# A change to a kernel

A Trainium2 kernel in raw Bass. Each change is traced through the code before it is run; then its result is given, and at the end why.

## The inputs

From the reference program:

~~~python
D_MODEL = 1024
BATCH = 1
SEQ = 256
DEPTH = 2
DEC_BATCH = 8
DEC_SEQ = 8
PAST_LEN = 2048
PAGE_SIZE = 128
POOL_GROUPS = 4
POOL_GROUP_DIM = 128
POOL_WIDTH = POOL_GROUPS * POOL_GROUP_DIM
POOL_WINDOWS = (2, 4, 8, 16)
POOL_BUF = max(POOL_WINDOWS) - 1
POOL_OUT_GROUP = D_MODEL // POOL_GROUPS
CONV_WIDTH = 512
CONV_KERNEL = 31
CONV_BUF = CONV_KERNEL - 1
DN_HEADS = 4
DN_DK = 128
DN_DV = 128
DN_QK = DN_HEADS * DN_DK
DN_V = DN_HEADS * DN_DV
QKV_WIDTH = 2 * DN_QK + DN_V
SHORT_KERNEL = 4
SHORT_BUF = SHORT_KERNEL - 1
CHUNK = 64
N_BRANCH = 3
POOL_OFF = 0
CONV_A_OFF = POOL_OFF + POOL_WIDTH
CONV_B_OFF = CONV_A_OFF + CONV_WIDTH
QKV_OFF = CONV_B_OFF + CONV_WIDTH
Z_OFF = QKV_OFF + QKV_WIDTH
DNA_OFF = Z_OFF + DN_V
DNB_OFF = DNA_OFF + DN_HEADS
GATE_OFF = DNB_OFF + DN_HEADS
IN_COLS = GATE_OFF + N_BRANCH * D_MODEL
D_FF = 2816
N_EXPERTS = 8
TOP_K = 2
D_FF_EXPERT = 1408
N_DENSE = (DEPTH + 1) // 2
N_MOE = DEPTH // 2
DEEPNORM_ALPHA = (2 * DEPTH) ** 0.25
~~~

The reference program's inputs, by name, type and shape:

~~~text
x_prompt: float32 [1, 256, 1024]
x_sample: float32 [8, 8, 1024]
state_pool: float32 [2, 8, 15, 512]
state_conv: float32 [2, 8, 30, 512]
state_qkv_conv: float32 [2, 8, 3, 1536]
state_delta: float32 [2, 8, 4, 128, 128]
w_in: float32 [2, 1024, 6664]
w_pool: float32 [2, 4, 128, 256]
pool_scale: float32 [2, 1024]
w_dw: float32 [2, 31, 512]
b_dw: float32 [2, 512]
conv_ln_g: float32 [2, 512]
conv_ln_b: float32 [2, 512]
w_conv_out: float32 [2, 512, 1024]
w_short: float32 [2, 4, 1536]
a_log: float32 [2, 4]
dt_bias: float32 [2, 4]
dn_norm_g: float32 [2, 128]
w_dn_out: float32 [2, 512, 1024]
w_out: float32 [2, 1024, 1024]
ln1_g: float32 [2, 1024]
ln1_b: float32 [2, 1024]
ffn_wg: float32 [1, 1024, 2816]
ffn_wu: float32 [1, 1024, 2816]
ffn_wd: float32 [1, 2816, 1024]
w_router: float32 [1, 1024, 8]
b_router: float32 [1, 8]
moe_wg: float32 [1, 8, 1024, 1408]
moe_wu: float32 [1, 8, 1024, 1408]
moe_wd: float32 [1, 8, 1408, 1024]
ln2_g: float32 [2, 1024]
ln2_b: float32 [2, 1024]
~~~

## The kernel

This version passes the check below. Parts that the changes do not touch are left out, as marked.

~~~python
import numpy as np
DEPTH, D, SEQ, NSEQ, TS = 2, 1024, 256, 8, 8
T = SEQ + NSEQ * TS
KT = D // 128
H = 4
CK, SK_, PB = 31, 4, 15
CB, SB = CK - 1, SK_ - 1
FT = 11
NE = 8
CAP = 128
ALPHA = (2 * DEPTH) ** 0.25
CHUNK = 64
# ... lines 13 to 30 left out
MG, MU, MD = 8, 8, FT
MN = MG + MU + MD
# ... lines 33 to 35 left out
MPOOL = (3, 6, 9, 12, 19, 22, 25)
PAR = {}
# ... lines 38 to 43 left out
CON = {}
# ... lines 45 to 52 left out
def build(nc, io):
# ... lines 54 to 57 left out
    ALU, ACT, AX = mybir.AluOpType, mybir.ActivationFunctionType, mybir.AxisListType
    ctx = ExitStack()
    with ctx:
# ... lines 61 to 91 left out
        (qxp, qxs, qh, qT, kT, vT, Z, S, oT, tp, ts, TEMP) = lay(
            max(E1, E2), ("qxp", [128, 2, SB + SEQ], f32), ("qxs", [128, 2, NSEQ, SB + TS], f32),
            ("qh", [128, 12, NSEQ, SB], f32),
            ("qT", [128, H, T], f32), ("kT", [128, H, T], f32), ("vT", [128, H, T], f32), ("Z", [128, H, T], f32),
            ("S", [128, H, 128], f32), ("oT", [128, H, T], f32),
            ("tp", [128, 12, SB], f32), ("ts", [128, 12, NSEQ, SB], f32))
# ... lines 98 to 103 left out
        (vblk, _) = lay(E3 - size([1, 2, T]) - 4 * size([1, H, 128]), ("vblk", [64, NSEQ, 128], f32))
        (pw, _) = lay(max(E1, E2), ("pw", [128, 2, PB + SEQ], f32))
# ... lines 106 to 111 left out
        (gexp, _) = lay(HT, ("gexp", [128, NE, 128], f32))
# ... lines 113 to 115 left out
        (yh0, yl0, yh1, rk, rc, _) = lay(ACC + size([128, KT, T]), ("yh0", [128, D], f32r), ("yl0", [128, D], f32r),
                                         ("yh1", [128, D], f32r), ("rk", [128, 5, 3, NE], f32), ("rc", [128, 2, 3, NE, NE], f32))
        (yl1, _) = lay(SQAT, ("yl1", [128, D], f32r))
        assert size([1, D]) <= size([1, KT, NE]) + size([1, NE]) + size([1, 2, T]) + size([1, T])
        yh, yl = (yh0, yh1), (yl0, yl1)
        (sqx, _) = lay(sum(size(s) for s in ([1, NCON], [1, DEPTH, NPAR], [1, KT, T])), ("sqx", [128, KT, T], f32))
        XS = sum(size(s) for s in ([1, NCON], [1, DEPTH, NPAR], [1, KT, T]))
        (xeh, xel, xth, xtl, hTh, hTl, PT, Pm, E7) = lay(
            XS, ("xeh", [128, 2, KT, 2 * CAP], f32r), ("xel", [128, KT, 2 * CAP], f32r),
            ("xth", [128, 3, D], f32r), ("xtl", [128, 3, D], f32r),
            ("hTh", [128, FT, CAP], f32r), ("hTl", [128, FT, CAP], f32r),
            ("PT", [CAP, 2, T], f32r), ("Pm", [128, 2, 3, 2, CAP], f32r))
        assert E7 <= XS + 2 * size([1, KT, T]) + 12 * UNIT * 4
        PS = [ctx.enter_context(nc.psum_tensor(f"ps{i}", [128, 512], f32)) for i in range(8)]
        def sem(name):
            return ctx.enter_context(nc.semaphore(name))
        def C(name, rows=128):
            o, w = CON[name]
            return con[0:rows, o:o + w]
        def ones(rows=128, n=128):
            return C("ones", rows).broadcast_to([rows, n])
        def picked(i):
            o, _ = CON["pick"]
# ... lines 139 to 141 left out
        def P(l, name, i=0):
            o, _ = PAR[name]
            return par[:, l, o + i:o + i + 1]
        def over(ap, n):
            return ap.unsqueeze(1).broadcast_to([ap.shape[0], n, ap.shape[1]])
# ... lines 147 to 153 left out
        hist_zero, vch, ach = sem("hist_zero"), sem("vch"), sem("ach")
# ... lines 155 to 160 left out
        ln_std, ln_norm, aff_done, caff_done = sem("ln_std"), sem("ln_norm"), sem("aff_done"), sem("caff_done")
# ... lines 162 to 173 left out
        f_hhi, f_hlo, acc_init = sem("f_hhi"), sem("f_hlo"), sem("acc_init")
        rt_done, rt_top, rt_exp, gx_made, gb_done, gb_copied = (
            sem("rt_done"), sem("rt_top"), sem("rt_exp"), sem("gx_made"), sem("gb_done"), sem("gb_copied"))
        xsum, asum, fsum, acc_summed = sem("xsum"), sem("asum"), sem("fsum"), sem("acc_summed")
        ab_made, ab_moved, rt_made, rt_moved = sem("ab_made"), sem("ab_moved"), sem("rt_made"), sem("rt_moved")
        pos_done, flag_made, gate_made = sem("pos_done"), sem("flag_made"), sem("gate_made")
        xt_mm, xt_act, xt_dve = sem("xt_mm"), sem("xt_act"), sem("xt_dve")
        m_raw = [sem(f"m_raw{i}") for i in range(MRAW)]
        m_hi, m_lop, m_lod, m_done = sem("m_hi"), sem("m_lop"), sem("m_lod"), sem("m_done")
        m_p, m_pt, m_ptc, m_gs = sem("m_p"), sem("m_pt"), sem("m_ptc"), sem("m_gs")
        m_g, m_xea, m_xev = sem("m_g"), sem("m_xea"), sem("m_xev")
# ... lines 185 to 188 left out
        def rows(t):
            return 128 if t < 2 else 64
        def cols(t):
            return slice(128 * t, 128 * t + rows(t))
# ... lines 193 to 195 left out
        FIRST = [sum(len(groups_of(v)) for v in range(u)) for u in range(NU)]
# ... lines 197 to 199 left out
        def bank_free(eng, l, g):
            n = l * len(GROUPS) + g - 4
            if n >= 0:
                eng.wait_ge(*evicted(*divmod(n, len(GROUPS))))
# ... lines 204 to 244 left out
        def shifts(l, w):
            return 16 * l + 8 * (w - 1)
# ... lines 247 to 252 left out
        def tap_at(l, i, k):
            return (l * (4 - PTAP) + i - PTAP) * CK + k + 1
        def e_range(l):
            return (0, 2) if l == 0 else (2, 2 + NE)
# ... lines 257 to 269 stand in the diff
        STEPS = []
        def whole(u):
            return [("part", (u, p)) for p in range(4)] + [("unit", u)]
        for u in range(N_QKV):
# ... lines 274 to 328 left out
        def _(sp):
# ... lines 330 to 336 left out
            def load_experts(l):
                lo, hi = e_range(l)
                with sp.Fori(lo, hi) as e:
                    for i in range(FU):
                        sp.wait_ge(f_lo, e * FU + (i + 1))
                        k = KT if i < 2 * FT else FT
                        if l == 0:
                            o = i * UNIT if i < 2 * FT else 2 * FT * UNIT + (i - 2 * FT) * FUNIT
                            src = io["w_ffn"][bass.ds(e, 1), :, o:o + k * 128].rearrange("e p n -> p (e n)")
                            dst = fraw[:, i % 5, 0:k * 128]
                        else:
# ... lines 348 to 353 left out
                            dst = fraw[:, i % 5, 0:k * 128].rearrange("p (k n) -> p k n", n=128)
                        sp.dma_start(dst, src).then_inc(fraw_in[i % 5], 16)
            sp.dma_start(X[:, 0:4, :], io["x"][:, 0:4, :]).then_inc(xa_in, 16)
            for l in range(DEPTH):
                load_block(l, 0)
                if l == 0:
                    sp.dma_start(X[:, 4:8, :], io["x"][:, 4:8, :]).then_inc(xb_in, 16)
# ... lines 361 to 365 left out
                if l == 0:
                    for dst, src in ((con[:, :], io["con"]), (wrt[:, :, :], io["w_router"]), (brt[:, :], io["b_router"])):
                        sp.dma_start(dst, src).then_inc(con_in, 16)
                for dst, src in ((wab[:, :, :], io["w_ab"][l]), (cxs[:, :, :, :], io["st_conv"][l]),
                                 (pxs[:, :, :, :], io["st_pool"][l])):
                    sp.dma_start(dst, src).then_inc(state_in, 16)
                for b in range(2, NB):
                    load_block(l, b)
                    if b == (U_G + 20) // 2:
# ... lines 375 to 377 left out
                        for dst, src in ((io["o_conv_p"][l], cxp[:, :, SEQ:]), (io["o_conv_s"][l], cxs[:, :, :, :]),
                                         (io["o_pool_p"][l], pxp[:, :, SEQ:]), (io["o_pool_s"][l], pxs[:, :, :, :]),
                                         (io["o_qkv_p"][l], tp[:, :, :]), (io["o_qkv_s"][l], ts[:, :, :, :])):
                            sp.dma_start(dst, src).then_inc(out_done, 16)
# ... lines 382 to 396 left out
                else:
# ... lines 398 to 404 left out
                    with sp.If(overflow(sp)):
                        sp.wait_ge(m_acc, 4 * NE)
                        load_experts(l)
            for m in range(0, KT, 2):
                sp.wait_ge(aff_done, shifts(DEPTH, 1) - KT + m + 2)
# ... lines 410 to 412 left out
        def _(pool):
# ... lines 414 to 468 left out
        def _(act):
            steps = [0]
            def link(ins):
                steps[0] += 1
                ins.then_inc(ach, 1)
                act.wait_ge(ach, steps[0])
# ... lines 475 to 483 left out
            def unit(l, u):
# ... lines 485 to 487 left out
                bank = gbank(l, FIRST[u])
# ... lines 489 to 538 left out
            def tap(l, i, k):
# ... lines 540 to 545 left out
                dst = cacc[:, i, :] if k == 0 else G[:, 20 + n % 4, :]
# ... lines 547 to 557 left out
            def qact(l, i):
                dst = (qT, kT, vT)[i // 4][:, i % 4, :]
# ... lines 560 to 586 left out
            def ln(l, w):
# ... lines 588 to 599 left out
                if (l, w) == (DEPTH - 1, 2):
                    for m in range(k):
                        act.wait_ge(ln_norm, n0 + m + 1)
                        act.activation(X[:, m, :], X[:, m, :], ACT.Identity, bias=P(l, "ln2_b", m)).then_inc(aff_done, 1)
# ... lines 604 to 630 left out
            def dsplit(l):
                act.wait_ge(unit_done, l * NU + U_YP)
                for i in range(4):
                    act.wait_ge(d_made, l * 8 + 2 * i + 2)
                    act.activation(Xh[:, 4 + i, :], dif[:, i, :], ACT.Copy).then_inc(split_hi, 1)
            def csplit(l):
                for m in range(4):
                    act.wait_ge(csilu, l * 4 + m + 1)
                    act.activation(Xh[:, m, :], cacc[:, m, :], ACT.Copy, scale=0.5).then_inc(split_hi, 1)
            def delta(l, t, name):
# ... lines 641 to 653 left out
                elif name == "cv":
                    act.activation(std[:, :], b[:, 0:T], ACT.Sqrt, scale=1.0 / 512, bias=1e-5).then_inc(inc, 1)
                elif name == "rs":
                    act.activation(std[0:8, :], b[0:8, 0:T], ACT.Sqrt, scale=1.0 / 128, bias=1e-6).then_inc(inc, 1)
# ... lines 658 to 668 left out
                elif name == "NT":
                    act.activation(NT[0:r, :, 0:r], b4[0:r], ACT.Copy).then_inc(inc, 1)
                elif name == "u":
                    if t < 2:
                        act.activation(uu[:, :, :], b4, ACT.Copy).then_inc(inc, 1)
                    else:
                        act.activation(uu[:, :, 0:r], b4, ACT.Copy).then_inc(inc, 1)
                elif name == "w":
                    act.activation(wT[:, :, 0:r], b4, ACT.Copy).then_inc(inc, 1)
                elif name == "v":
                    act.activation(vn[0:r, :, :], b[0:r, :].rearrange("p (h n) -> p h n", h=H), ACT.Copy).then_inc(inc, 1)
# ... lines 680 to 691 left out
            def rms(l, h):
                act.wait_ge(o_made, l * 4 + h + 1)
                act.activation(Xh[:, 4 + h, :], oT[:, h, :], ACT.Copy).then_inc(split_hi, 1)
            def mix(l, m):
                act.wait_ge(mix_done, l * 8 + m + 1)
                act.activation(Mh[:, m, :], G[:, m, :], ACT.Copy).then_inc(split_hi, 1)
            def fhead(e, i):
# ... lines 699 to 701 left out
                act.activation(fh[:, i % 3, 0:w], fraw[:, i % 5, 0:w], ACT.Copy).then_inc(f_hi, 1)
            def ffn(l):
                lo, hi = e_range(l)
                def hhead(e, j):
# ... lines 706 to 709 left out
                    act.activation(Hh[:, j, :], hf[:, j % 2, :], ACT.Copy).then_inc(f_hhi, 1)
# ... lines 711 to 724 left out
                    fhead(lo, 0)
                    fhead(lo, 1)
                with act.Fori(lo, hi - 1) as e:
                    one(e)
                    fhead(e + 1, 0)
# ... lines 730 to 737 stand in the diff
                        act.wait_ge(gb_done, 2 * t + half + 1)
                        act.activation(gbc[:, 4 * half:4 * half + 4, cols(t)],
                                       PS[6 + half][:, :].rearrange("p (e n) -> p e n", e=4)[:, :, 0:rows(t)], ACT.Copy)\
                            .then_inc(gb_copied, 1)
            def mhead(n):
                w = mwidth(n % MN)
                act.wait_ge(*m_loaded(n))
                if n >= MS:
                    act.wait_ge(m_done, n - MS + 1)
# ... lines 747 to 753 stand in the diff
                mhead(2)
# ... lines 755 to 765 stand in the diff
                    act.activation(dst, PS[(7, 6, 0, 1)[n]][:, :].rearrange("p (k n) -> p k n", k=2), ACT.Copy)\
                        .then_inc(m_xea, 1)
                def y_head(e):
                    act.wait_ge(m_done, (e + 1) * MN)
                    if e >= 2:
                        act.wait_ge(m_sc, 8 * (e // 2))
                    for c in range(2):
                        act.activation(yh[e % 2][:, 512 * c:512 * c + 512], PS[6 + c][:, :], ACT.Copy, scale=gslot[:, e:e + 1])\
                            .then_inc(m_yhi, 1)
                for n in range(MT):
                    e, i = divmod(n, MN)
                    if i == 0 and e:
# ... lines 778 to 789 stand in the diff
                        act.wait_ge(m_pt, e // 2 + 1)
                        for j in range(2):
                            act.activation(PT[:, j, :], PS[3 + j][:, 0:T], ACT.Copy).then_inc(m_ptc, 1)
                    if i == MG + MU - 1:
                        if e < NE - 2:
                            gathered(e, 0)
                        for c in range(3):
                            k = min(4, FT - 4 * c)
                            act.wait_ge(m_t, e * 3 + (c + 1))
                            act.activation(hTh[:, 4 * c:4 * c + k, :],
                                           PS[3 + c][:, 0:128 * k].rearrange("p (k n) -> p k n", k=k), ACT.Copy)\
                                .then_inc(m_thi, 1)
                        if e < NE - 2:
                            gathered(e, 2)
                y_head(NE - 1)
            for m in range(KT):
                if m % 4 == 0:
                    act.wait_ge(xa_in if m < 4 else xb_in, 16)
                act.activation(Xh[:, m, :], X[:, m, :], ACT.Copy).then_inc(split_hi, 1)
                if m % 4 == 3:
                    head(m // 4)
            for l in range(DEPTH):
# ... lines 812 to 835 left out
                        rms(l, x)
                    elif kind == "mix":
                        mix(l, x)
                if l == 0:
                    ffn(l)
                else:
                    router(l)
                    experts()
                    with act.If(overflow(act)):
                        act.wait_ge(m_acc, 4 * NE)
                        for m in range(KT):
                            act.activation(Xh[:, m, :], X[:, m, :], ACT.Copy).then_inc(split_hi, 1)
                        gates_everywhere()
# ... lines 849 to 851 left out
        def _(pe):
# ... lines 853 to 856 left out
            def part(l, u, p):
# ... lines 858 to 862 left out
                if u < U_YP or u >= U_WO:
# ... lines 864 to 866 left out
                    for k in (2 * p, 2 * p + 1):
                        if u == 0:
                            pe.wait_ge(split_lo, x_split(l) - KT + k + 1)
# ... lines 870 to 902 left out
            def eight(w, bank, x_ready, made):
                for k in range(KT):
                    if x_ready:
                        pe.wait_ge(aff_done, x_ready + k + 1)
                    ins = pe.matmul(bank[0:8, 0:T], w[:, k, :], X[:, k, :], start=(k == 0), stop=(k == KT - 1))
                ins.then_inc(made, 1)
            def by_token(bank, done):
                for t in range(3):
                    ins = pe.transpose(bank[0:rows(t), 8 * t:8 * t + 8], std[0:8, cols(t)], C("ident", 8)[:, 0:8])
                ins.then_inc(done, 1)
# ... lines 913 to 919 left out
            def ln(l, w):
                k, n0 = 8, ln_at(l, w)
                if w == 1:
                    pe.wait_ge(*read(l, 2, "s31"))
                    pe.wait_ge(xsum, (l + 1) * (KT - 1))
# ... lines 925 to 927 left out
                pe.matmul(PS[6][:, 0:T], ones(), rstd[:, :], start=True, stop=True).then_inc(ln_sum, 1)
# ... lines 929 to 932 left out
            def delta(l, t, name):
# ... lines 934 to 1025 left out
                elif name in ("o0", "o1"):
# ... lines 1027 to 1031 left out
                    for h in heads:
                        ins = pe.matmul(out4(h, 128, 64), vn[q, h, :], aT[q, h, q], start=False, stop=(h == H - 1),
                                        skip_group_check=True)
# ... lines 1035 to 1047 left out
                elif name == "v":
                    pe.wait_ge(*read(l, t, "p"))
                    for h in heads:
                        ins = pe.transpose(out4(h, r, 128), uu[:, h, 0:r], C("ident"))
# ... lines 1052 to 1054 left out
                        ins = pe.matmul(out4(h, 128, 64), vn[0:64, h, :], aT[0:64, h, 0:64], start=True, stop=True)
                else:
                    h, half = int(name[1]), int(name[2])
                    if half == 0:
# ... lines 1059 to 1076 stand in the diff
                    for e in range(NE):
                        if e % 4 == 0 and t:
                            pe.wait_ge(gb_copied, 2 * t + e // 4 - 1)
                        ins = pe.matmul(PS[6 + e // 4][:, 128 * (e % 4):128 * (e % 4) + rows(t)], gexp[0:rows(t), e, :],
                                        C("ident", rows(t))[:, 0:rows(t)], start=True, stop=True)
# ... lines 1082 to 1096 stand in the diff
                        for t in range(3):
                            ins = pe.matmul(bank[:, 256 * k:256 * k + 256], src[0:rows(t), t, f:f + 128],
                                            Pm[0:rows(t), pair % 2, t, :, :].rearrange("p a n -> p (a n)"),
                                            start=(t == 0), stop=(t == 2))
                    ins.then_inc(m_g, 1)
                def gather_next(e, n):
                    gather(PS[(7, 6, 0, 1)[n]], xtl if e % 2 else xth, e // 2 + 1, n)
                def slots(e):
                    if e:
                        pe.wait_ge(m_tlo, 3 * e)
                    pe.wait_ge(m_p, e + 2)
# ... lines 1108 to 1121 left out
                def scatter(pair, m):
# ... lines 1123 to 1127 left out
                    c = slice(128 * m, 128 * m + 128)
# ... lines 1129 to 1133 left out
                def wide(n, banks, w, xh, xl, first, last):
                    pe.wait_ge(*m_rest(n))
                    for c in range(len(banks)):
                        v = min(512, w - 512 * c)
                        o = banks[c][:, 0:v]
                        s = slice(512 * c, 512 * c + v)
                        pe.matmul(o, xl, mh[:, n % MS, s], start=first, stop=False)
# ... lines 1141 to 1155 stand in the diff
                        pe.wait_ge(m_silu, e * 3)
# ... lines 1157 to 1169 stand in the diff
                                slots(e)
                        if k >= SCAT and e and e % 2 == 0:
                            scatter(e // 2 - 1, k - SCAT)
                    for k in range(SCAT, MU):
                        wide(e * MN + MG + k, PS[3:6], FUNIT, *fed(k), False, k == MU - 1)
                    if e < NE - 2:
                        pe.wait_ge(m_p, 2 * (e // 2) + 4)
# ... lines 1177 to 1186 left out
                    if e < NE - 2:
# ... lines 1188 to 1190 left out
                        pe.wait_ge(m_xea, XA0 + 2 * e + 1)
                        pe.wait_ge(m_xev, XV0 + 2 * e + 1)
# ... lines 1193 to 1251 left out
        def _(dve):
# ... lines 1253 to 1257 left out
            def link(ins):
                dve.wait_ge(vch, step(ins))
            def seqs(ap):
                return ap.rearrange("p (b t) -> p b t", b=NSEQ)
            def qconv(l, i):
                dst = (qT, kT, vT)[i // 4][:, i % 4, :]
# ... lines 1264 to 1281 left out
            def qact(l, i):
                dst = (qT, kT, vT)[i // 4][:, i % 4, :]
# ... lines 1284 to 1287 left out
            def glu(l, i):
# ... lines 1289 to 1291 left out
                dve.scalar_tensor_tensor(out=cxs[:, i, :, CB:], in0=seqs(std[:, SEQ:T]), scalar=1.0,
                                         in1=cxs[:, i, :, CB:], op0=ALU.add, op1=ALU.mult).then_inc(glu_done, 1)
            def z_silu(l, i):
                dve.wait_ge(*evicted(l, U_Z + i))
                dve.scalar_tensor_tensor(out=Z[:, i, :], in0=sq[:, i % 2, :], scalar=1.0, in1=Z[:, i, :],
                                         op0=ALU.add, op1=ALU.mult).then_inc(z_done, 1)
            def ab_part(l):
                a = PAR["dt"][0]
                dve.wait_ge(ab_copied, l + 1)
                dve.tensor_tensor(tmp3[:, 0, :, :], ab[:, :, 0:4], over(par[:, l, a:a + 4], 3), ALU.add).then_inc(ab_dve, 1)
# ... lines 1302 to 1399 left out
            def acc_start(l):
                dve.wait_ge(aff_done, shifts(l, 2))
                dve.tensor_scalar(acc[:, :, :], X[:, :, :], ALPHA, None, ALU.mult).then_inc(acc_init, 1)
# ... lines 1403 to 1426 left out
            def delta(l, t, name):
# ... lines 1428 to 1440 left out
                if name[0] == "n":
                    i = int(name[1])
                    dst = (qT if i < 4 else kT)[:, i % 4, :]
# ... lines 1444 to 1487 left out
                elif name == "A":
                    link(dve.tensor_tensor(decT[0:r, :, 0:r], decT[0:r, :, 0:r], over(C("cum_" + p, r), H), ALU.mult))
                    dve.wait_ge(*read(l, 0, "n3"))
                    dst = eg[:, :, :] if t < 2 else wT[:, :, 64:128]
# ... lines 1492 to 1496 left out
                    link(dve.tensor_tensor(XX[0:r, :, 0:r], XX[0:r, :, 0:r], over(C("ident", r)[:, 0:r], H), ALU.add))
                    dve.wait_ge(*read(l, t, "NT"))
                    link(dve.tensor_tensor(YY[0:r, :, 0:r], NT[0:r, :, 0:r], lev(0, "lev0t"), ALU.mult))
                    dve.tensor_tensor(YY[0:r, :, 0:r], YY[0:r, :, 0:r], over(C("ident", r)[:, 0:r], H), ALU.add)\
# ... lines 1501 to 1503 left out
                elif name[0] in "xy":
# ... lines 1505 to 1510 left out
                    dve.tensor_tensor(m[0:r, :, 0:r], m[0:r, :, 0:r], b4[0:r], ALU.add).then_inc(inc, 1)
                elif name in ("p0", "p1"):
                    q = slice(64 * int(name[1]), 64 * int(name[1]) + 64)
                    dve.wait_ge(*read(l, t, "u"))
                    dve.tensor_tensor(vn[q, :, :], uu[q, :, :], b4[q], ALU.subtract).then_inc(inc, 1)
# ... lines 1516 to 1522 left out
                elif name == "p":
# ... lines 1524 to 1527 left out
                    dve.tensor_tensor(at[0], at[0], both[:, :, :, 0, :], ALU.subtract).then_inc(inc, 1)
                elif name == "o":
                    dve.wait_ge(*read(l, t, "p"))
                    dve.tensor_tensor(oT[:, :, cols(t)], oT[:, :, cols(t)], b4, ALU.add).then_inc(inc, 1)
                elif name == "v":
                    dve.wait_ge(*read(l, t, "v"))
                elif name[0] == "s":
                    h, half = int(name[1]), int(name[2])
# ... lines 1536 to 1551 left out
            def wrest(n):
# ... lines 1553 to 1557 left out
                dve.tensor_tensor(Wl[:, n % 3, :], raw[:, b % 3, u % 2, :],
                                  Wh[:, n % 3, :].bitcast(f32), ALU.subtract).then_inc(w_lo, 1)
            def part(l, u, p):
# ... lines 1561 to 1564 left out
                for m in (2 * p, 2 * p + 1):
                    dve.wait_ge(*evicted(l, FIRST[U_YP] + m))
                    dve.scalar_tensor_tensor(out=G[:, m, :], in0=G[:, m, :], scalar=1.0, in1=yb[:, m % 2, :],
                                             op0=ALU.add, op1=ALU.mult).then_inc(yp_done, 1)
            def branch(l, u, gate0, last_branch):
# ... lines 1570 to 1572 left out
                for i in range(2):
                    g = FIRST[u] + i
                    m = 2 * (u - (U_YD if last_branch else U_YC)) + i
                    dve.scalar_tensor_tensor(out=tt[:, i, :], in0=G[:, gate0 + m, :], scalar=1.0, in1=gbank(l, g)[:, 0:T],
                                             op0=ALU.add, op1=ALU.mult).then_inc(evict_dve, 1)
# ... lines 1578 to 1583 left out
            def mix(l, m):
                dve.wait_ge(split_hi, split(l, "m", m))
                dve.tensor_tensor(Ml[:, m, :], G[:, m, :], Mh[:, m, :].bitcast(f32), ALU.subtract).then_inc(split_lo, 1)
            def unit(l, u):
# ... lines 1588 to 1593 left out
                elif u >= U_WO:
                    m = u - U_WO
                    dve.wait_ge(unit_done, l * NU + u + 1)
                    dve.scalar_tensor_tensor(out=X[:, m, :], in0=X[:, m, :], scalar=2 * ALPHA, in1=gbank(l, FIRST[u])[:, 0:T],
                                             op0=ALU.mult, op1=ALU.add).then_inc(evict_dve, 1)
            def ffn(l):
                lo, hi = e_range(l)
                def rest(e, j):
                    dve.wait_ge(f_hhi, e * FT + (j + 1))
                    dve.tensor_tensor(Hl[:, j, :], hf[:, j % 2, :], Hh[:, j, :].bitcast(f32), ALU.subtract).then_inc(f_hlo, 1)
                dve.wait_ge(acc_init, 1 if l == 0 else 3)
                with dve.Fori(lo, hi) as e:
# ... lines 1606 to 1619 left out
                    for m in range(8):
                        dve.wait_ge(f_done, e * FU + (3 + 2 * FT + m + 1))
                        dve.wait_ge(f_dev, e * 8 + (m + 1))
                        dve.tensor_tensor(acc[:, m, :], acc[:, m, :], PS[(2 * FT + m) % 6][:, 0:T], ALU.add).then_inc(f_dev, 1)
                dve.wait_ge(f_dev, 8 + 8 * hi)
# ... lines 1625 to 1636 stand in the diff
                dve.tensor_tensor(rc[:, 0], lj, le, ALU.is_gt)
                link(dve.tensor_tensor(rc[:, 1], lj, le, ALU.is_equal))
                link(dve.tensor_tensor(rc[:, 1], rc[:, 1], first, ALU.mult))
                link(dve.tensor_tensor(rc[:, 0], rc[:, 0], rc[:, 1], ALU.add))
                link(dve.tensor_reduce(cnt, rc[:, 0], AX.X, ALU.add))
                dve.tensor_scalar(cnt, cnt, 1.5, None, ALU.is_lt).then_inc(gx_made, 1)
                link(dve.tensor_reduce(mx, lg, AX.X, ALU.max))
                dve.tensor_tensor(ex, lg, mx.broadcast_to([128, 3, NE]), ALU.subtract).then_inc(rt_top, 1)
            def gate_weights():
                ex, cnt, den = rk[:, 2], rk[:, 3], rk[:, 4, :, 0:1]
                dve.wait_ge(rt_exp, 1)
                dve.wait_ge(gx_made, 1)
                link(dve.tensor_tensor(ex, ex, cnt, ALU.mult))
                link(dve.tensor_reduce(den, ex, AX.X, ALU.add))
                link(dve.reciprocal(den, den))
                ins = dve.tensor_tensor(gate[:, :, 0:NE], ex, den.broadcast_to([128, 3, NE]), ALU.mult)
                ins.then_inc(gate_made, 1)
                dve.wait_ge(gate_made, 1)
            def gates_everywhere():
                for t in range(3):
                    if t:
                        dve.wait_ge(gb_done, 2 * t)
                    dve.tensor_copy(gexp[:, :, :], along(gate[:, t, 0:NE], 128)).then_inc(gx_made, 1)
            def mlo(n):
                if pooled(n):
                    return
                w = mwidth(n % MN)
                dve.wait_ge(m_hi, n + 1)
# ... lines 1665 to 1685 stand in the diff
                    dve.tensor_copy(dst, PS[(7, 6, 0, 1)[n]][:, :].rearrange("p (k n) -> p k n", k=2)).then_inc(m_xev, 1)
                def y_rest(e):
                    for c in range(2):
                        dve.wait_ge(m_yhi, 2 * e + c + 1)
                        s = slice(512 * c, 512 * c + 512)
                        dve.scalar_tensor_tensor(out=yl[e % 2][:, s], in0=PS[6 + c][:, :], scalar=gslot[:, e:e + 1],
                                                 in1=yh[e % 2][:, s].bitcast(f32), op0=ALU.mult, op1=ALU.subtract).then_inc(m_ylo, 1)
                def add(pair, m):
# ... lines 1694 to 1725 stand in the diff
                        for c in range(3):
                            w = min(512, FUNIT - 512 * c)
                            s = slice(512 * c, 512 * c + w)
                            dve.tensor_tensor(sg1[:, s], sg1[:, s], PS[3 + c][:, 0:w], ALU.mult).then_inc(m_h, 1)
                        if e < NE - 2:
                            gathered(e, 1)
                        for c in range(3):
                            k = min(4, FT - 4 * c)
                            dve.wait_ge(m_thi, e * 3 + (c + 1))
                            dve.tensor_tensor(hTl[:, 4 * c:4 * c + k, :],
                                              PS[3 + c][:, 0:128 * k].rearrange("p (k n) -> p k n", k=k),
                                              hTh[:, 4 * c:4 * c + k, :].bitcast(f32), ALU.subtract).then_inc(m_tlo, 1)
# ... lines 1738 to 1742 left out
                dve.wait_ge(m_acc, 4 * NE)
            for m in range(KT):
                dve.wait_ge(split_hi, m + 1)
                dve.tensor_tensor(Xl[:, m, :], X[:, m, :], Xh[:, m, :].bitcast(f32), ALU.subtract).then_inc(split_lo, 1)
# ... lines 1747 to 1749 left out
            for l in range(DEPTH):
# ... lines 1751 to 1794 left out
                else:
                    router(l)
                    experts(l)
                    with dve.If(overflow(dve)):
                        dve.wait_ge(asum, 2 * (KT - 1))
# ... lines 1800 to 1808 left out
def _constants():
    i, j = np.arange(128)[:, None], np.arange(128)[None, :]
    out = np.zeros((128, NCON), np.float32)
    def put(name, a):
        o, w = CON[name]
        out[:a.shape[0], o:o + w] = a.reshape(a.shape[0], w)
    put("ident", (i == j).astype(np.float32))
    put("ones", np.ones((128, 1), np.float32))
    put("pick", np.tile((np.arange(15) == 7).astype(np.float32), (128, 1)))
    for p, n, c in (("p", 128, CHUNK), ("s", 64, TS)):
        a, b = i[:n], j[:, :n]
        same = a // c == b // c
        put("cum_" + p, (same & (a <= b)).astype(np.float32))
        put("blk_" + p, same.astype(np.float32))
        put("strict_" + p, (same & (a > b)).astype(np.float32))
        put("ind_" + p, (a // c == np.arange(8)[None]).astype(np.float32))
    lev = [((i >> (s + 1)) == (j >> (s + 1))) & ((i >> s) & 1 == 1) & ((j >> s) & 1 == 0) for s in range(6)]
    put("lev", np.stack(lev, 1).astype(np.float32))
# ... lines 1827 to 1833 stand in the diff
    return np.moveaxis(a.reshape(a.shape[:-1] + (-1, 128)), -1, 0)
def kernel(**inputs):
    import concourse.bacc as bacc
    from concourse import mybir
    from concourse.bass_utils import run_bass_kernel_spmd
    a = {k: np.asarray(v) for k, v in inputs.items()}
# ... lines 1840 to 1843 left out
    x = np.concatenate([a["x_prompt"][0], a["x_sample"].reshape(-1, D)], 0)
# ... lines 1845 to 1908 left out
~~~

## The check

Each version is built for the chip and then run in the instruction-level simulator with its race detector on. The run must end, and the outputs must be finite and agree with the reference within bounds. A version can fail by a data race, a semaphore race, a deadlock, NaN or inf, wrong values, a read of memory that it has not written, or a refusal by the build. The simulator fills memory that was never written with NaN and refuses most reads of bytes that still belong to an earlier tile.

## Change 1, to the kernel above

~~~diff
--- before.py
+++ after.py
@@ -257,13 +257,13 @@
         def mwidth(i):
             return FUNIT if i < MG + MU else D
         def pooled(n):
-            return n % MN in MPOOL
+            return n % MN in MPOOL or n < 3
         def m_rest(n):
             mine = pooled(n)
             return (m_lop if mine else m_lod), sum(pooled(v) == mine for v in range(n + 1))
         def m_loaded(n):
             return m_raw[n % MRAW], (n // MRAW + 1) * 16
-        XA0, XV0 = 6, 2
+        XA0, XV0 = 4, 4
         def overflow(eng):
             eng.wait_ge(flag_made, 1)
             return eng.value_load(flag[0:1, 0:1], min_val=0, max_val=1) > 0
@@ -730,8 +730,7 @@
                     fhead(e + 1, 1)
                 one(hi - 1)
             def router(l):
-                act.wait_ge(rt_made, 1)
-                act.activation(std[0:8, :], PS[6][0:8, 0:T], ACT.Copy).then_inc(rt_moved, 1)
+                pass
             def gates_everywhere():
                 for t in range(3):
                     for half in range(2):
@@ -747,7 +746,7 @@
                 act.activation(mh[:, n % MS, 0:w], mraw[:, n % MRAW, 0:w], ACT.Copy).then_inc(m_hi, 1)
             def experts():
                 for q in range(6):
-                    t, half = divmod(q, 2)
+                    half, t = divmod(q, 3)
                     act.wait_ge(xt_mm, q + 1)
                     act.activation(xth[0:rows(t), t, 512 * half:512 * half + 512], PS[q][0:rows(t), :], ACT.Copy)\
                         .then_inc(xt_act, 1)
@@ -755,11 +754,13 @@
                 act.wait_ge(rt_top, 1)
                 act.activation(rk[:, 2], rk[:, 2], ACT.Exp).then_inc(rt_exp, 1)
                 mhead(3)
-                for n in range(6):
-                    act.wait_ge(m_g, n + 1)
-                    dst = xeh[:, 0, 2 * n:2 * n + 2, :] if n < 4 else xel[:, 2 * n - 8:2 * n - 6, :]
-                    act.activation(dst, PS[(7, 6, 0, 1, 2, 3)[n]][:, :].rearrange("p (k n) -> p k n", k=2), ACT.Copy)\
+                def gathered_first(n):
+                    act.wait_ge(m_g, 2 * n + 1)
+                    act.activation(xeh[:, 0, 2 * n:2 * n + 2, :],
+                                   PS[7 if n % 2 == 0 else 5][:, :].rearrange("p (k n) -> p k n", k=2), ACT.Copy)\
                         .then_inc(m_xea, 1)
+                gathered_first(0)
+                gathered_first(1)
                 def gathered(e, n):
                     act.wait_ge(m_g, 8 + 4 * e + n + 1)
                     dst = xel[:, 2 * n:2 * n + 2, :] if e % 2 else xeh[:, (e // 2 + 1) % 2, 2 * n:2 * n + 2, :]
@@ -778,12 +779,14 @@
                         y_head(e - 1)
                     if n and n + 3 < MT:
                         mhead(n + 3)
+                    if n in (1, 2):
+                        gathered_first(n + 1)
                     if i == MG - 1:
                         act.wait_ge(m_done, e * MN + MG)
                         for c in range(3):
                             w = min(512, FUNIT - 512 * c)
                             act.activation(sg1[:, 512 * c:512 * c + w], PS[c][:, 0:w], ACT.Silu).then_inc(m_silu, 1)
-                    if i == 4 and e % 2 == 0:
+                    if i == (4 if e else 6) and e % 2 == 0:
                         act.wait_ge(m_gs, e // 2 + 1)
                         act.activation(gslot[:, e:e + 2], PS[3][:, 0:2], ACT.Copy).then_inc(m_ptc, 1)
                     if i == 4 and e % 2:
@@ -1059,18 +1062,22 @@
                         pe.wait_ge(vblk_made, l * 4 + h + 1)
                     ins = pe.matmul(b[:, :], kd[0:64, h, :], vblk[:, 4 * half:4 * half + 4, :], start=True, stop=True)
                 ins.then_inc(dmm, 1)
+            def keep_busy(n):
+                for _ in range(n):
+                    pe.matmul(PS[6][:, 64:64 + T], C("ident"), con[:, 0:T], start=True, stop=True)
             def router(l):
-                eight(wrt, PS[6], shifts(l, 2) - KT, rt_made)
-                for q in range(6):
-                    t, half = divmod(q, 2)
-                    for k in range(4):
-                        ins = pe.transpose(PS[q][0:rows(t), 128 * k:128 * k + 128], X[:, 4 * half + k, cols(t)], C("ident"))
-                    ins.then_inc(xt_mm, 1)
-                    if q == 1:
-                        router_tokens()
-            def router_tokens():
-                pe.wait_ge(rt_moved, 1)
-                by_token(PS[7], rt_done)
+                for k in range(KT):
+                    pe.wait_ge(aff_done, shifts(l, 2) - KT + k + 1)
+                    for t in range(3):
+                        ins = pe.matmul(PS[7][0:rows(t), 8 * t:8 * t + 8], X[:, k, cols(t)], wrt[:, k, :],
+                                        start=(k == 0 and t == 0), stop=(k == KT - 1), skip_group_check=True)
+                    if k == KT - 1:
+                        ins.then_inc(rt_done, 1)
+                    for t in range(3):
+                        ins = pe.transpose(PS[3 * (k // 4) + t][0:rows(t), 128 * (k % 4):128 * (k % 4) + 128], X[:, k, cols(t)],
+                                           C("ident"))
+                        if k % 4 == 3:
+                            ins.then_inc(xt_mm, 1)
             def gates_everywhere():
                 for t in range(3):
                     pe.wait_ge(gx_made, t + 2)
@@ -1082,15 +1089,18 @@
                         if e % 4 == 3:
                             ins.then_inc(gb_done, 1)
             def experts():
+                keep_busy(4)
                 pe.wait_ge(gx_made, 1)
                 for t in range(3):
                     for s in range(t + 1):
-                        pe.matmul(PS[7][0:rows(t), 8 * t:8 * t + 8],
-                                  C("upto", rows(s))[:, 0:rows(t)] if s == t else ones(rows(s), rows(t)),
-                                  rk[0:rows(s), 3, s, :], start=(s == 0), stop=(s == t))
+                        ins = pe.matmul(PS[7][0:rows(t), 8 * t:8 * t + 8],
+                                        C("upto", rows(s))[:, 0:rows(t)] if s == t else ones(rows(s), rows(t)),
+                                        rk[0:rows(s), 3, s, :], start=(s == 0), stop=(s == t))
+                ins.then_inc(pos_done, 1)
                 for s in range(3):
-                    ins = pe.matmul(PS[7][:, 32:40], ones(rows(s)), rk[0:rows(s), 3, s, :], start=(s == 0), stop=(s == 2))
+                    ins = pe.matmul(PS[6][:, 0:8], ones(rows(s)), rk[0:rows(s), 3, s, :], start=(s == 0), stop=(s == 2))
                 ins.then_inc(pos_done, 1)
+                keep_busy(4)
                 def gather(bank, src, pair, n):
                     for k in range(2):
                         f = 256 * n + 128 * k
@@ -1141,15 +1151,26 @@
                         pe.matmul(o, xh, ml[:, n % MS, s], start=False, stop=False)
                         ins = pe.matmul(o, xh, mh[:, n % MS, s], start=False, stop=last)
                     ins.then_inc(m_done, 1)
-                pe.wait_ge(m_p, 2)
-                pe.wait_ge(xt_act, 6)
-                for n in range(8):
-                    if n >= 2:
-                        pe.wait_ge(xt_dve, n - 1 if n < 4 else 6)
-                    gather(PS[(7, 6, 0, 1, 2, 3, 4, 5)[n]], xth if n < 4 else xtl, 0, n % 4)
+                def gather_first(n):
+                    if n == 0:
+                        pe.wait_ge(m_p, 2)
+                        pe.wait_ge(xt_act, 3)
+                    elif n == 1:
+                        pe.wait_ge(xt_act, 6)
+                        pe.wait_ge(xt_dve, 6)
+                    else:
+                        pe.wait_ge(m_xea, n - 1)
+                        pe.wait_ge(m_xev, n - 1)
+                    gather(PS[7 if n % 2 == 0 else 5], xth, 0, n)
+                    if n == 0:
+                        pe.wait_ge(xt_dve, 3)
+                        pe.wait_ge(flag_made, 1)
+                    gather(PS[6 if n % 2 == 0 else 4], xtl, 0, n)
+                gather_first(0)
+                gather_first(1)
                 for e in range(NE):
                     h = slice(CAP * (e % 2), CAP * (e % 2) + CAP)
-                    if e <= NE - 2:
+                    if 1 <= e <= NE - 2:
                         pe.wait_ge(m_xea, XA0 + 2 * e)
                         pe.wait_ge(m_xev, XV0 + 2 * e)
                     if e:
@@ -1157,13 +1178,18 @@
                     def fed(k):
                         return xeh[:, e // 2 % 2, k, h], xel[:, k, h]
                     for k in range(8 + SCAT):
+                        if not e and k < MG and k % 2 == 0:
+                            pe.wait_ge(m_xea, k // 2 + 1)
+                            pe.wait_ge(m_xev, k // 2 + 1)
                         if k < MG:
                             wide(e * MN + k, PS[0:3], FUNIT, *fed(k), k == 0, k == MG - 1)
                         else:
                             if k == MG:
                                 pe.wait_ge(m_ptc, 3 * (e // 2) + (3 if e % 2 else 1))
                             wide(e * MN + k, PS[3:6], FUNIT, *fed(k - MG), k == MG, False)
-                        if k == 2:
+                        if not e and k < 2:
+                            gather_first(k + 2)
+                        if k == (2 if e else 5):
                             if e % 2:
                                 places_turned(e)
                             else:
@@ -1625,12 +1651,10 @@
             def router(l):
                 lg, mx, ex, cnt = rk[:, 0], rk[:, 1, :, 0:1], rk[:, 2], rk[:, 3]
                 link(dve.memset(rk[:, :, :, :], 0.0))
-                mlo(0)
-                mlo(1)
+                dve.memset(posm[:, :, :], 0.0)
                 dve.wait_ge(rt_done, 1)
-                for t in range(3):
-                    ins = dve.tensor_tensor(lg[0:rows(t), t, :], PS[7][0:rows(t), 8 * t:8 * t + 8], brt[0:rows(t), :], ALU.add)
-                link(ins)
+                dve.tensor_tensor(lg[:, 0:2, :], PS[7][:, 0:16].rearrange("p (t e) -> p t e", t=2), over(brt[:, :], 2), ALU.add)
+                link(dve.tensor_tensor(lg[0:64, 2, :], PS[7][0:64, 16:24], brt[0:64, :], ALU.add))
                 le = lg.unsqueeze(3).broadcast_to([128, 3, NE, NE])
                 lj = lg.unsqueeze(2).broadcast_to([128, 3, NE, NE])
                 first = C("before").rearrange("p (e j) -> p e j", e=NE).unsqueeze(1).broadcast_to([128, 3, NE, NE])
@@ -1665,21 +1689,24 @@
                 dve.tensor_tensor(ml[:, n % MS, 0:w], mraw[:, n % MRAW, 0:w],
                                   mh[:, n % MS, 0:w].bitcast(f32), ALU.subtract).then_inc(m_lod, 1)
             def experts(l):
-                mlo(2)
+                def x_rest(half):
+                    for t in range(3):
+                        q = 3 * half + t
+                        s = slice(512 * half, 512 * half + 512)
+                        dve.wait_ge(xt_act, q + 1)
+                        dve.tensor_tensor(xtl[0:rows(t), t, s], PS[q][0:rows(t), :], xth[0:rows(t), t, s].bitcast(f32),
+                                          ALU.subtract).then_inc(xt_dve, 1)
+                x_rest(0)
                 dve.wait_ge(pos_done, 1)
-                dve.memset(gate[:, :, NE:], 0.0)
-                link(dve.memset(posm[:, :, :], -1.0))
-                for t in range(3):
-                    r = rows(t)
-                    link(dve.tensor_tensor(posm[0:r, t, 0:NE], PS[7][0:r, 8 * t:8 * t + 8], rk[0:r, 3, t, :], ALU.mult))
-                    link(dve.tensor_scalar(posm[0:r, t, 0:NE], posm[0:r, t, 0:NE], 1.0, None, ALU.subtract))
-                link(dve.tensor_reduce(rk[:, 1, 0, 0:1], PS[7][:, 32:40], AX.X, ALU.max))
-                dve.tensor_scalar(flag[:, :], rk[:, 1, 0, 0:1], CAP + 0.5, None, ALU.is_gt).then_inc(flag_made, 1)
+                dve.tensor_tensor(posm[:, 0:2, 0:NE], PS[7][:, 0:16].rearrange("p (t e) -> p t e", t=2), rk[:, 3, 0:2, :], ALU.mult)
+                link(dve.tensor_tensor(posm[0:64, 2, 0:NE], PS[7][0:64, 16:24], rk[0:64, 3, 2, :], ALU.mult))
                 def places(e):
-                    for t in range(3):
-                        ins = dve.tensor_scalar(Pm[:, e // 2 % 2, t, e % 2, :], C("slot"), posm[:, t, e:e + 1], None,
-                                                ALU.is_equal)
-                    ins.then_inc(m_p, 1)
+                    for t, n, r in ((0, 2, 128), (2, 1, 64)):
+                        ins = dve.tensor_tensor(
+                            Pm[0:r, e // 2 % 2, t:t + n, :, :],
+                            C("slot", r).unsqueeze(1).unsqueeze(1).broadcast_to([r, n, 2, CAP]),
+                            posm[0:r, t:t + n, e:e + 2].unsqueeze(3).broadcast_to([r, n, 2, CAP]), ALU.is_equal)
+                    ins.then_inc(m_p, 2)
                 def gathered(e, n):
                     dve.wait_ge(m_g, 8 + 4 * e + n + 1)
                     dst = xel[:, 2 * n:2 * n + 2, :] if e % 2 else xeh[:, (e // 2 + 1) % 2, 2 * n:2 * n + 2, :]
@@ -1694,32 +1721,35 @@
                     dve.wait_ge(m_sc, 8 * pair + m + 1)
                     dve.tensor_tensor(acc[:, m, :], acc[:, m, :], PS[6 + m % 2][:, 0:T], ALU.add).then_inc(m_acc, 1)
                 places(0)
-                places(1)
-                for q in range(6):
-                    t, half = divmod(q, 2)
-                    s = slice(512 * half, 512 * half + 512)
-                    dve.wait_ge(xt_act, q + 1)
-                    dve.tensor_tensor(xtl[0:rows(t), t, s], PS[q][0:rows(t), :], xth[0:rows(t), t, s].bitcast(f32),
-                                      ALU.subtract).then_inc(xt_dve, 1)
-                gate_weights()
-                for n in (6, 7):
-                    dve.wait_ge(m_g, n + 1)
-                    dve.tensor_copy(xel[:, 2 * n - 8:2 * n - 6, :], PS[n - 2][:, :].rearrange("p (k n) -> p k n", k=2))\
-                        .then_inc(m_xev, 1)
-                acc_start(l)
-                dve.wait_ge(acc_init, 2)
+                dve.wait_ge(pos_done, 2)
+                link(dve.tensor_reduce(rk[:, 1, 0, 0:1], PS[6][:, 0:8], AX.X, ALU.max))
+                dve.tensor_scalar(flag[:, :], rk[:, 1, 0, 0:1], CAP + 0.5, None, ALU.is_gt).then_inc(flag_made, 1)
+                x_rest(1)
+                def gathered_first(n):
+                    dve.wait_ge(m_g, 2 * n + 2)
+                    dve.tensor_copy(xel[:, 2 * n:2 * n + 2, :],
+                                    PS[6 if n % 2 == 0 else 4][:, :].rearrange("p (k n) -> p k n", k=2)).then_inc(m_xev, 1)
+                gathered_first(0)
+                gathered_first(1)
                 for n in range(MT):
                     e, i = divmod(n, MN)
                     if i == 0 and e:
                         y_rest(e - 1)
                     if n + 3 < MT:
                         mlo(n + 3)
+                    if n in (1, 2):
+                        gathered_first(n + 1)
+                    if n == 2:
+                        gate_weights()
+                    if n == 7:
+                        acc_start(l)
+                        dve.wait_ge(acc_init, 2)
                     if SCAT <= i < SCAT + 8 and e and e % 2 == 0:
                         add(e // 2 - 1, i - SCAT)
-                    if i in (5, 7) and e % 2 == 0 and e < NE - 2:
+                    if i == 5 and e % 2 == 0 and e < NE - 2:
                         if e:
                             dve.wait_ge(m_pt, e // 2)
-                        places(e + 2 + (i - 5) // 2)
+                        places(e + 2)
                     if i == MG + MU - 1:
                         dve.wait_ge(m_silu, e * 3 + 3)
                         dve.wait_ge(m_done, e * MN + MG + MU)
@@ -1827,7 +1857,7 @@
     put("lev0t", lev[0].T.astype(np.float32))
     put("invcnt", np.tile(np.concatenate([1.0 / np.minimum(np.arange(16) + 1, w) for w in WINDOWS]).astype(np.float32), (128, 1)))
     put("upto", (i <= j).astype(np.float32))
-    put("slot", np.tile(np.arange(128, dtype=np.float32), (128, 1)))
+    put("slot", np.tile(np.arange(1, 129, dtype=np.float32), (128, 1)))
     put("before", np.tile((np.arange(NE)[None, :] < np.arange(NE)[:, None]).astype(np.float32).ravel(), (128, 1)))
     return out
 def _tiles(a):
~~~

### Trace

1. Hunks in order.
 - `pooled` adds n < 3; `XA0, XV0` go from 6, 2 to 4, 4.
 - ACT `router` becomes `pass`. `xth` is copied half-major. Four `gathered_first` calls read PS[7]/PS[5]. The e = 0 `gslot` copy moves to i = 6.
 - PE `router` accumulates token-major logits in PS[7] and interleaves transposes into PS[0..5]. `keep_busy` writes PS[6][:, 64:384]. The totals move from PS[7][:, 32:40] to PS[6][:, 0:8], and `pos_done` gets two increments.
 - PE `gather_first` uses banks 7, 6, 5, 4. `slots(0)` moves to k = 5.
 - DVE drops `mlo(0..2)`, clears `posm` early, drops the memset of `gate[:, :, NE:]`, writes `Pm` in pairs (`m_p` +2), splits `x_rest`, and moves `gate_weights` to n = 2 and `acc_start` to n = 7.
 - The `slot` constant runs 1..128.

2. Router accumulation. Only k = 0, t = 0 has `start`; it clears the bits of the PS[7] bank over 128 partitions. At k = 0 the t = 1 columns 8:16 and t = 2 columns 16:24 find clear bits and overwrite; k = 1..7 add. The Trainium skill's PSUM page gives exactly this idiom for disjoint columns. The transposes use other banks. `rt_done` sits on the k = 7, t = 2 matmul, and matmuls complete in order. The logits are sound.

3. Transposes. Bank `3 * (k // 4) + t` gives q = 0,1,2 at k = 3 and q = 3,4,5 at k = 7. ACT uses `half, t = divmod(q, 3)`, and `x_rest` uses `q = 3 * half + t`. All three agree. Does `gather_first(0)` read too early? n = 0 needs features 0..255, in half 0, covered by `xt_act` 3 and `xt_dve` 3. n = 1 needs 256..511 and waits for 6 of both, which also frees PS[5] and PS[4]. n = 2, 3 need half 1, already complete.

4. Gather counts. Each `gather_first` increments `m_g` twice: high 1, 3, 5, 7 and low 2, 4, 6, 8. ACT waits 2n+1, DVE 2n+2. The total 8 fits `8 + 4 * e + n + 1`. `m_xea` and `m_xev` each reach 4, then gain 2 per e; at e = 1 the wait is 6 on each. At e = 0 the waits are 1, 2, 3, 4 at k = 0, 2, 4, 6, matching chunk k // 2. Reuse of banks 7/6 at n = 2 waits for 1, and of 5/4 at n = 3 for 2.

5. Is there a cycle? PE runs `wide(0)`, then `gather_first(2)`, which needs the first evacuations; those precede both loops. ACT reaches `gathered_first(2)` in loop n = 1 after `mhead(4)`, and PE asks for `m_xea` 3 only at k = 4. `slots(0)` follows `wide(5)`; ACT asks for `m_gs` at n = 6. PE asks for `m_ptc` 1 at k = 8. No circular wait appears in the printed part.

6. Places. `slot` 1..128 matches positions without the subtraction; zero means not selected. The free dimensions are n, 2, CAP. Rows 64:128 of t = 2 are no longer written; the printed gather takes `0:rows(t)`. `m_p` reaches 2 at the first call and 4 at i = 5, matching `2 * (e // 2) + 4`. The posm ranges are cleared and then written before being read.

7. Gate. `gate_weights` runs after `gathered_first(3)` in DVE loop n = 2. PE at k = 5 has seen only `m_xev` 3 and `m_rest(5)`, both before the gate write. An explicit wait on `gate_made` would have to stand in the omitted lines of `slots`, and so would any reader of `gate[:, :, NE:]`; neither is judged. `acc_start` at n = 7 precedes the first `add`, at e = 2.

8. Pool takes the low parts of 0, 1, 2. `m_rest` counts by the same predicate, and `mlo` returns for those n. `m_rest(4)` becomes `m_lod` 1, from the first DVE `mlo` that does work. The Pool loop is omitted.

9. PS[6] around the totals. PE issues three matmuls into `PS[6][:, 0:8]` with `ins.then_inc(pos_done, 1)`, then immediately `keep_busy(4)`, four matmuls into `PS[6][:, 64:64 + T]`. What holds those four back until DVE has read? DVE executes `dve.wait_ge(pos_done, 2)` and `tensor_reduce(..., PS[6][:, 0:8], ...)`. PE's first wait after the totals is in `gather_first(0)`, after the filler. `pe.wait_ge(flag_made, 1)` protects the low gather into PS[6], but stands behind the filler.

10. Does the offset of 64 columns help? The bytes are disjoint, so the values 0:8 survive; `start=True` clears bits, not data. But columns 64:384 and 0:8 share one 2 KiB bank and all four quadrants. The Trainium skill's PSUM page says a TensorE write and a VectorE read on one bank and quadrant collide even at different columns, with no arbitration. The filler may still run when `pos_done` reaches 2: DVE does two products and `places(0)` meanwhile, while four fp32 matmuls of 320 columns stream. Nothing orders the pair either way.

11. Is the first `keep_busy(4)` similar? It precedes the totals on PE, and no printed engine reads PS[6] then; the old ACT copy of PS[6] is gone. In PS[7], DVE reads positions after `pos_done` 1 while PE writes only PS[6], so that split is clean. The exposure lies solely in the second filler.

12. Forecast: indices, counts and bank reuse in the gathers hold up. The fault met first is the unordered pair on PS[6], second `keep_busy(4)` against the totals reduction. It should be reported as a PSUM bank conflict if the detector works per bank; with a byte-only detector the version could pass. The omitted Pool loop and `slots` waits add residual doubt, also on the side of a data race.

Verdict before the run: it fails with a data race (chance of passing: 45 in 100).

### Result

The version failed with a data race.

~~~text
PsumBankConflict: PSUM bank conflict (core 0): DVE READ(ps6) and the earlier PE WRITE(ps6) both use PSUM bank 6, partitions 0-31, and nothing orders them: the earlier instruction is PE instruction #5790 and engine DVE is only synchronized with PE instructions through #5786.
Prior Instruction I-11902 :  PE Matmult out=[dt.float32@ps6_set+64:[[512, 128], [1, 320]]] in=[dt.float32@con_49_set:[[2016, 128], [1, 320]], dt.float32@con_49_set:[[2016, 128], [1, 128]]] start_tensor_calc=True stop_tensor_calc=True tile_size=(128, 128) tile_position=(0, 0) 
Current Instruction I-18076 : DVE TensorReduce wait:S[pos_done]>=2 out=[dt.float32@rk_124_set+24:[[120, 128], [1, 1]]] in=[dt.float32@ps6_set:[[512, 128], [1, 8]]] op=AluOpType.max axis=AxisListType.X  update:S[vch]++1
~~~

## Trying a fix

Steps 9 and 10 found this: PE #5790 is the last matmul of the second `keep_busy(4)`, `ps6_set+64`; DVE's wait for `pos_done` 2 covers PE only through #5786, the totals. The filler must precede the totals, so that `pos_done` 2 covers it too.

~~~diff
--- before.py
+++ after.py
@@ -1098,8 +1098,8 @@
                                         rk[0:rows(s), 3, s, :], start=(s == 0), stop=(s == t))
                 ins.then_inc(pos_done, 1)
+                keep_busy(4)
                 for s in range(3):
                     ins = pe.matmul(PS[6][:, 0:8], ones(rows(s)), rk[0:rows(s), 3, s, :], start=(s == 0), stop=(s == 2))
                 ins.then_inc(pos_done, 1)
-                keep_busy(4)
                 def gather(bank, src, pair, n):
                     for k in range(2):
~~~

The positions in PS[7] are still released by `pos_done` 1, while the filler uses only PS[6]. Both fillers now complete before `pos_done` 2, and the next PE write to PS[6] waits for `flag_made`. No count changes and no wait is added, so no new cycle arises. The remaining risk is a hidden second fault, chiefly the read of `gate` in the left-out lines of `slots`, now that `gate_weights` runs at n = 2. Chance of passing: 72 in 100.

The patched version passed the check.

The run confirms that with the second filler ahead of the totals the check reports no conflict on PS[6] and no fault behind it; the patched version was not run on a chip. This is a cure, with no wait added. "Must precede" is too strong: `pe.wait_ge(flag_made, 1)` before the filler would also do. Given up is filler between the totals and the first gather's wait on `m_p`; the totals now queue behind four more matmuls.

## Why change 1 failed

The deciding rule is in the Trainium skill's PSUM page: two engines on one bank and quadrant collide even at different columns. Before the change no filler existed. The totals lay in `PS[7][:, 32:40]`, and PE's next write to PS[7], the first gather, waited for `m_p` 2, which DVE raised only after its reduction.

On a chip a run in which they overlap would be harmed: `PSUM_COLLISION`, mostly with wrong data for the reader. The chip was not run.

The trace in hindsight. Steps 9 and 10 decided it, and the message bears them out.

Recounted: gather increments 1 to 8, `m_xea` and `m_xev` at 4 and then 6, and the half-major bank map all agree with the code. Step 11 holds as well: the first filler has no printed rival.

Step 10's "may still run" is a timing estimate; the missing order carries the finding. The result settles step 12's doubt over a byte-only detector: the check works per bank. The patched version keeps the gather, place and gate code, so those doubts close for the simulator. Steps 5, 7 and 8 leaned on left-out lines of `slots` and Pool.

To carry over. When filler matmuls are added behind a semaphore increment, list which other engine reads or writes that PSUM bank after the increment. Disjoint columns do not separate the accesses; another free bank, a different quadrant of the bank, a wait on the reader, or a place ahead of the increment that the reader waits for does.
